# A change to a kernel

A Trainium2 kernel in raw Bass. Each change is traced through the code before it is run; then its result is given, and at the end why.

## The inputs

From the reference program:

~~~python
D_MODEL = 2048
BATCH = 1
SEQ = 256
DEPTH = 2
MIX = D_MODEL
HALF = MIX // 2
HEAD_DIM = 128
N_HEADS = HALF // HEAD_DIM
POOL_WINDOWS = (2, 4, 8, 16)
POOL_GROUPS = len(POOL_WINDOWS)
POOL_GW = HALF // POOL_GROUPS
MOBA_BLOCK = 256
MOBA_TOPK = 3
MOBA_Q_CHUNK = 64
DSA_TOPK_MAX = 256
DSA_IDX_HEADS = 8
DSA_IDX_DIM = 64
DSA_Q_CHUNK = 128
CONV_WIDTH = 31
N_EVEN = (DEPTH + 1) // 2
N_ODD = DEPTH // 2
EVEN_WIDTHS = (HALF, HALF, HALF, HALF, MIX)
EVEN_IN = 4 * HALF + MIX
ODD_WIDTHS = (HALF, HALF, HALF, DSA_IDX_HEADS * DSA_IDX_DIM, DSA_IDX_HEADS, DSA_IDX_DIM, HALF, HALF, MIX)
ODD_IN = 5 * HALF + DSA_IDX_HEADS * DSA_IDX_DIM + DSA_IDX_HEADS + DSA_IDX_DIM + MIX
EPS = 1e-6
NEG_INF = -1e30
kernel_name = 'hybrid_pool_moba_dsa_conformer_trunk'
_drawn_inputs = setup_inputs
def setup_inputs(seed: int = 0) -> dict:
    key = jax.random.key(seed)
    ks = jax.random.split(key, 18)
    f32 = jnp.float32
    def nrm(k, shape, s):
        return jax.random.normal(k, shape, f32) * s
    return {
        'x': nrm(ks[0], (BATCH, SEQ, D_MODEL), 1.0),
        'c': nrm(ks[1], (BATCH, D_MODEL), 1.0),
        'norm_g': 1.0 + nrm(ks[2], (DEPTH, D_MODEL), 0.02),
        'ada_w': nrm(ks[3], (DEPTH, D_MODEL, 3 * D_MODEL), 0.5 * D_MODEL ** -0.5),
        'ada_b': nrm(ks[4], (DEPTH, 3 * D_MODEL), 0.02),
        'w_out': nrm(ks[5], (DEPTH, MIX, D_MODEL), MIX ** -0.5),
        'ev_w_in': nrm(ks[6], (N_EVEN, D_MODEL, EVEN_IN), D_MODEL ** -0.5),
        'pool_w': nrm(ks[7], (N_EVEN, POOL_GROUPS, POOL_GW, POOL_GW), POOL_GW ** -0.5),
        'pool_scale': 1.0 + nrm(ks[8], (N_EVEN, HALF), 0.1),
        'moba_qn': 1.0 + nrm(ks[9], (N_EVEN, HEAD_DIM), 0.02),
        'moba_kn': 1.0 + nrm(ks[10], (N_EVEN, HEAD_DIM), 0.02),
        'od_w_in': nrm(ks[11], (N_ODD, D_MODEL, ODD_IN), D_MODEL ** -0.5),
        'dsa_qn': 1.0 + nrm(ks[12], (N_ODD, HEAD_DIM), 0.02),
        'dsa_kn': 1.0 + nrm(ks[13], (N_ODD, HEAD_DIM), 0.02),
        'conv_w': nrm(ks[14], (N_ODD, CONV_WIDTH, HALF), CONV_WIDTH ** -0.5),
        'conv_b': nrm(ks[15], (N_ODD, HALF), 0.02),
        'conv_ln_g': 1.0 + nrm(ks[16], (N_ODD, HALF), 0.02),
        'conv_ln_b': nrm(ks[17], (N_ODD, HALF), 0.02),
    }
def setup_inputs(seed=0):
    import zlib
    import numpy as np
    out = dict(_drawn_inputs(seed))
    spreads = {}
    factors = {'norm_g': 5.089,
     'ada_b': 2.986,
     'pool_scale': 3.602,
     'moba_qn': 8.0,
     'moba_kn': 8.0,
     'dsa_qn': 8.0,
     'dsa_kn': 8.0,
     'conv_b': 8.0,
     'conv_ln_g': 8.0,
     'conv_ln_b': 8.0}
    for name, (base, spread) in spreads.items():
        noise = np.random.default_rng([zlib.crc32(name.encode()), seed]).standard_normal(out[name].shape)
        drawn = base * np.exp(spread * noise) if base else spread * noise
        out[name] = __import__('jax').numpy.asarray(drawn.astype(out[name].dtype))
    for name, factor in factors.items():
        out[name] = (out[name] * factor).astype(out[name].dtype)
    return out
~~~

## The kernel

This version passes the check below. Parts that the changes do not touch are left out, as marked.

~~~python
from contextlib import ExitStack
import concourse.bass as bass
from concourse import mybir
F32 = mybir.dt.float32
F32R = mybir.dt.float32r
ALU = mybir.AluOpType
ACT = mybir.ActivationFunctionType
AX_X = mybir.AxisListType.X
P = 128
D_MODEL = 2048
SEQ = 256
HALF = D_MODEL // 2
KC = D_MODEL // P
HC = HALF // P
QT = SEQ // P
# ... lines 16 to 19 left out
IDX_HEADS = 8
IDX_DIM = 64
CONV_WIDTH = 31
PAD = CONV_WIDTH - 1
KEYS = P + SEQ
U0, Q0, V0, G0, O0 = 0, 8, 24, 32, 48
AB1, QI1, KW1, Q1, V1, G1, O1 = 64, 80, 84, 85, 101, 109, 125
N_SLABS = 141
AHEAD = 2
K0, K1 = Q0 + 8, Q1 + 8
PIECE = 1024
UNITS = D_MODEL // P
GROUP = 4
# ... lines 33 to 43 stand in the diff
def wide_done(i):
    return 2 * (i + 1) + 4
C_C = 0
C_NORM = C_C + KC
C_ADAB = C_NORM + 2 * KC
C_PSC = C_ADAB + len(PIECES) * HC
C_QK = C_PSC + HC
C_CW = C_QK + 4
C_CB = C_CW + HC * CONV_WIDTH
# ... lines 53 to 58 stand in the diff
    first = 4 * UNITS
    for w0, w1, rate in UNIT_RATES:
# ... lines 61 to 67 left out
    for w0, w1, taps in ((72, 86, 7), (86, 94, 8), (94, 98, 3), (98, 101, 8), (101, 102, 4), (102, 104, 7),
                         (104, 106, 4), (106, 110, 6)):
# ... lines 70 to 75 left out
def build(nc, xT, params, pool_w, w_slabs, ada_units, x1_dram, outT):
    ctx = ExitStack()
    with ctx:
        def sb(name, shape, dt=F32):
            return ctx.enter_context(nc.sbuf_tensor(name, shape, dt))
        def sem(name):
            return ctx.enter_context(nc.semaphore(name))
        raw = sb("raw", [P, 4, 8, P])
# ... lines 84 to 90 stand in the diff
            pre = early.enter_context(nc.sbuf_tensor("pre", [P, RING - 4, PIECE], F32))
        both_g = sb("both_g", [P, KC, 2, SEQ], F32R)
        ghi, glo = both_g[:, :, 0, :], both_g[:, :, 1, :]
        X = sb("X", [P, KC, SEQ])
        V = sb("V", [P, QT, HALF])
        Y = sb("Y", [P, HC, SEQ])
        U = sb("U", [P, HC, PAD + SEQ])
        T = sb("T", [P, 2, SEQ])
        SG = sb("SG", [P, 2, SEQ])
# ... lines 100 to 105 left out
        ident = sb("ident", [P, P])
        ones = sb("ones", [P, P])
        QI = sb("QI", [P, IDX_HEADS // 2, SEQ])
        KW = sb("KW", [P, SEQ])
        KI = sb("KI", [P, SEQ])
        par = sb("par", [P, N_PAR])
        cact = sb("cact", [P, KC])
# ... lines 113 to 118 stand in the diff
        nm = sb("nm", [P, 2, QT])
        ls = sb("ls", [P, 2, QT])
# ... lines 121 to 128 left out
        psum = [ctx.enter_context(nc.psum_tensor(f"bank{i}", [P, 512], F32)) for i in range(8)]
        Z, S, PT, O, M, XB = psum[0:2], psum[2:4], psum[4], psum[5], psum[6], psum[7]
# ... lines 131 to 137 left out
        x_in = [sem(f"x_in{i}") for i in range(2)]
        raw_in = [sem(f"raw_in{i}") for i in range(4)]
        wide_in = [sem(f"wide_in{i}") for i in range(4)]
        ada_in = [sem(f"ada_in{i}") for i in range(RING)]
        hi_done = sem("hi_done")
        lo_done = sem("lo_done")
# ... lines 144 to 152 stand in the diff
        pool_self = sem("pool_self")
        dve_seq = sem("dve_seq")
# ... lines 155 to 163 left out
        q_read = sem("q_read")
# ... lines 165 to 169 left out
        qk_stat = sem("qk_stat")
# ... lines 171 to 174 left out
        gain_ready = sem("gain_ready")
# ... lines 176 to 182 left out
        pv_done, o_copied = sem("pv_done"), sem("o_copied")
# ... lines 184 to 192 left out
        def run(eng, w0, w1, step):
            with eng.Fori(0, (w1 - w0) // 2) as t:
                step(w0, t)
                step(w0 + 1, t)
            if (w1 - w0) % 2:
                step(w1 - 1, None)
        def now(w, t):
            return w if t is None else w + 2 * t
        def unit_slot(n):
            return n % RING if n < FIRST else n % 4
        def unit_uses(n, t):
            uses = n // RING + 1 if n < FIRST else -(-FIRST // RING) + (n - FIRST) // 4 + 1
            return uses if t is None else uses + t
        def unit_at(n):
            slot = unit_slot(n)
            return ada[:, slot, :] if slot < 4 else pre[:, slot - 4, :]
# ... lines 209 to 213 left out
        def x_written(eng, layer, count):
            last = (O0, O1)[layer] + count - 1
# ... lines 216 to 222 stand in the diff
            return w // 2 if t is None else w // 2 + t
        def wide_tiles(i):
# ... lines 225 to 227 left out
        def load_wide(eng, i):
            if i >= 4:
# ... lines 230 to 237 stand in the diff
                if w >= UNSPLIT + 2:
                    eng.wait_ge(lo_done, 2 * now(w, t) + half + 1)
                elif not half:
                    eng.wait_ge(pe_half, wide_done(w - 4))
# ... lines 242 to 252 left out
        def _(sp):
            sp.sem_inc(lo_done, 4 + 2 * UNSPLIT)
            sp.sem_inc(ada_done, 4)
            sp.dma_start(par[:], params).then_inc(par_in, 16)
            def load_units(n, count, t):
                for u in range(count):
                    unit = n + u if t is None else n + u + 4 * t
                    if n >= FIRST:
                        sp.wait_ge(ada_done, unit + 1)
                    elif unit >= RING:
# ... lines 263 to 301 stand in the diff
                    run(sp, w0, w1, step)
            for j in range(KC - 4, KC):
                w = O1 + j
                sp.wait_ge(z_free[w % 2], w // 2 + 2)
                sp.dma_start(outT[:, j:j + 1, :], X[:, j:j + 1, :]).then_inc(last_store, 16)
            sp.wait_ge(last_store, 4 * 16)
        @block.gpsimd
        def _(pool):
            n = [0]
            def own(ins):
# ... lines 312 to 319 stand in the diff
            pool.affine_select(out=ident[:], in_=ident[:], compare_op=ALU.not_equal, fill=1.0, base=0,
                               pattern=[[-1, P]], channel_multiplier=1).then_inc(const, 1)
            pool.memset(U[:, :, 0:PAD], 0.0).then_inc(const, 1)
            pool.iota(rc[:], pattern=[[1, 16]], base=1, channel_multiplier=0,
                      allow_small_or_imprecise_dtypes=True).then_inc(const, 1)
            for c0, c1, q0 in ((0, P, 0), (P, KEYS, P)):
                own(pool.iota(D[:, c0:c1], pattern=[[1, c1 - c0]], base=-q0, channel_multiplier=-1,
# ... lines 327 to 335 stand in the diff
                own(pool.partition_all_reduce(squared, squared, P, bass.bass_isa.ReduceOp.add))
                for q in range(QT):
                    pool.dma_start(qsum[:, q, w - Q1:w - Q1 + 1], squared[0:1, q * P:(q + 1) * P])\
                        .then_inc(q_sum[w % 2], 16)
            def slopes(layer, heads=range(HC)):
                mask = D if layer == 0 else MK
                for h in heads:
                    a = HC * layer + h
                    if a >= 2:
                        pool.wait_ge(s_added, a - 1)
                    pool.tensor_scalar(DS[:, a % 2, :], mask[:], 2.0 ** -(h + 1), None, ALU.mult)\
                        .then_inc(ds_ready, 1)
# ... lines 348 to 359 left out
            def add_square(j):
# ... lines 361 to 365 left out
                pool.sem_inc(stat_done, 1)
            def store_x(layer, m):
# ... lines 368 to 385 stand in the diff
            for c0, c1, q0 in ((0, P, 0), (P, KEYS, P)):
# ... lines 387 to 404 stand in the diff
                q_stats(w)
            pool.wait_ge(mask_ready, 1)
# ... lines 407 to 418 left out
        def _(act):
# ... lines 420 to 426 left out
            def hi(w, t, halves=(0, 1)):
                for half in halves:
                    slot = half_slot(w, half)
                    act.wait_ge(raw_in[slot], 16 * half_uses(w, half, t))
                    if w >= UNSPLIT + 2:
                        act.wait_ge(pe_half, 2 * now(w, t) + half + 1)
                    act.activation(whi[:, slot], raw[:, slot], ACT.Copy).then_inc(hi_done, 1)
# ... lines 434 to 438 left out
            def square_x(i, j):
                if i >= 2:
                    act.wait_ge(stat_done, i - 1)
                act.activation(T[:, i % 2, :], X[:, j, :], ACT.Square).then_inc(sq_done, 1)
            def full_h(chunks):
                for j in chunks:
                    col = shift_col(0, j)
                    act.wait_ge(xr_done, j + 1)
                    act.activation(X[:, j, :], X[:, j, :], ACT.Identity, bias=mod[:, col:col + 1])\
                       .then_inc(h_done, 1)
                    act.wait_ge(h_done, j + 1)
                    act.activation(hhi[:, j, :], X[:, j, :], ACT.Copy).then_inc(hhi_done, 1)
# ... lines 451 to 456 left out
            def step_qk(w, t, q0, kind, layer):
                hi(w + AHEAD, t)
                evict_qk(w, t, q0, kind, layer)
            def evict_qk(w, t, q0, kind, layer):
                product(w, t)
                gain = qgain[:, layer:layer + 1] if kind == "q" else 1.0
                act.activation(X[:, bass.ds(now(w, t) - q0, 1), :].rearrange("p a t -> p (a t)"),
                               Z[w % 2][:, 0:SEQ], ACT.Copy, scale=gain)
                if layer and w - q0 >= 2:
                    act.wait_ge(q_sum[w % 2], 16 * QT * ((w - q0) // 2))
                act.activation(T[:, w % 2, :], Z[w % 2][:, 0:SEQ], ACT.Square).then_inc(z_free[w % 2], 1)
# ... lines 468 to 504 left out
            def attend(layer, i):
# ... lines 506 to 526 left out
                if 0 <= i + 1 < HC:
                    col = C_QK + 2 * layer + 1
# ... lines 529 to 538 left out
            def pool_evict(g):
                act.wait_ge(pool_mm, g + 1)
                for o in range(2):
                    j = 2 * g + o
                    act.activation(Y[:, j, :], PT[:, o * SEQ:(o + 1) * SEQ], ACT.Copy,
                                   scale=par[:, C_PSC + j:C_PSC + j + 1]).then_inc(pool_out, 1)
# ... lines 545 to 547 left out
            act.activation(ctmp[:], par[:, C_C:C_C + KC], ACT.Exp, scale=-1.0).then_inc(cexp, 1)
            for l in range(2):
                own(act.activation(qgain[:, l:l + 1], par[:, C_QK + 2 * l:C_QK + 2 * l + 1], ACT.Copy,
                                   scale=float(P) ** -0.5))
# ... lines 552 to 593 stand in the diff
                    evict_v(w, V0, 0)
# ... lines 595 to 721 left out
        def _(pe):
# ... lines 723 to 725 left out
            def keep_warm(count, out=PT[:, 0:P]):
                for _ in range(count):
                    mm(out, ones[:], ident[:], start=True, stop=True)
# ... lines 729 to 765 left out
            def wide_chunk(layer, w0, c):
# ... lines 767 to 777 left out
                for s in range(count):
                    half, k = (count * c + s) // 8, (count * c + s) % 8
                    last = mm(wide(s), whi[:, half_slot(w0, half), k, :], hlo[:, c, :], start=False,
# ... lines 781 to 783 left out
            def unsplit_chunk(c):
                pe.wait_ge(h_done, c + 1)
                for s in range(WIDE[0]):
# ... lines 787 to 789 left out
                    last = mm(wide(s), wide_tiles(i)[:, k, :], X[:, c, :], start=(c == 0 and s % 2 == 0),
# ... lines 791 to 793 left out
            def slab_h(w, t):
                slab(w, t, hhi, hlo)
            def slab_g(w, t):
                slab(w, t, ghi, glo)
# ... lines 798 to 802 left out
            def x_stat(i, runtime=None):
                pe.wait_ge(sq_done, (i if runtime is None else runtime) + 1)
                by_token(M, T[:, i % 2, :], i % KC == 0, i % KC == KC - 1).then_inc(stat_done, 1)
            def spread_token(i):
                pe.wait_ge(diag_ready, i + 1)
# ... lines 808 to 835 stand in the diff
                pe.wait_ge(d_ready, g + 1)
# ... lines 837 to 868 left out
            def attend(layer, v0, w):
# ... lines 870 to 900 left out
                if 0 <= i - 2 < HC:
                    a, h = HC * layer + i - 2, i - 2
# ... lines 903 to 909 stand in the diff
                    mm(O[:, P:SEQ], V[:, 1, h * P:(h + 1) * P], PTs[:, a % 2, SEQ:KEYS],
                       start=False, stop=True).then_inc(pv_done, 1)
            def logits(hh):
                c, p0 = hh // 2, IDX_DIM * (hh % 2)
                keys = KW if p0 == 0 else KI
                if hh == 0:
                    pe.wait_ge(z_free[KW1 % 2], KW1 // 2 + 2)
# ... lines 917 to 921 left out
                mm(S[hh % 2][:, 0:P], QI[p0:p0 + IDX_DIM, c, 0:P], keys[p0:p0 + IDX_DIM, 0:P],
# ... lines 923 to 995 stand in the diff
                    slab_h(w, None)
# ... lines 997 to 1025 stand in the diff
            slab_h(85, None)
            pe.wait_ge(z_free[KW1 % 2], KW1 // 2 + 2)
# ... lines 1028 to 1037 left out
            for w in range(V1, 117):
# ... lines 1039 to 1048 left out
                if w == 110:
                    pe.wait_ge(conv_seq, N_TAPS)
                    for j in range(HC):
                        ins = mm(XB[:, 0:SEQ], ones[:], Y[:, j, :], start=(j == 0), stop=(j == HC - 1))
# ... lines 1053 to 1065 stand in the diff
            def seq(ins):
                n[0] += 1
                ins.then_inc(dve_seq, 1)
            def settle():
                dve.wait_ge(dve_seq, n[0])
            def lo(w, t, halves=(0, 1)):
                for half in halves:
                    s = half_slot(w, half)
# ... lines 1074 to 1112 stand in the diff
                scales = mod[:, p * HC + 4 * h0:p * HC + 4 * h1].rearrange("p (h c) -> p h c", c=4)[:, :, 0:2]
                out, gain = (a.rearrange("p (h c) -> p h c", c=2) for a in (
                    hgain[:, j:j + 2 * (h1 - h0)], par[:, col:col + 2 * (h1 - h0)]))
                return dve.scalar_tensor_tensor(out, scales, 1.0, gain, ALU.add, ALU.mult)
            def make_gain(layer, g, h0=0):
                dve.wait_ge(mod_done, H_PIECE[layer][g] + 1)
                gain_cols(layer, g, h0, 2).then_inc(gain_ready, 1)
# ... lines 1120 to 1137 left out
            def token_diag():
                for q in range(QT):
# ... lines 1140 to 1147 stand in the diff
                dve.scalar_tensor_tensor(X[:, j, :], X[:, j, :], hgain[:, j:j + 1], factors,
                                         ALU.mult, ALU.mult).then_inc(xr_done, 1)
            def lower_h(layer, j):
                col = shift_col(layer, j)
# ... lines 1152 to 1200 left out
            def pool_branch(g):
# ... lines 1202 to 1218 left out
                for c in range(2):
                    ins = dve.tensor_tensor(d[:, c, 0:win], src[:, c, 16:16 + win], u[:, c, 16:16 + win],
# ... lines 1221 to 1225 left out
            def attend(layer, i):
                if 0 <= i < HC:
# ... lines 1228 to 1232 left out
                    for q, (c0, c1) in enumerate(((0, P), (P, KEYS))):
                        ins = dve.scalar_tensor_tensor(SP[:, a % 2, c0:c1], S[a % 2][:, c0:c1],
# ... lines 1235 to 1264 left out
            def conv(w):
                for j, k in plan.get(w, ()):
# ... lines 1267 to 1271 left out
                    else:
                        dve.wait_ge(conv_seq, taps[0] - 1)
                        ins = dve.scalar_tensor_tensor(Y[:, j, :], U[:, j, k:k + SEQ], par[:, wcol:wcol + 1],
# ... lines 1275 to 1278 left out
            seq(dve.tensor_scalar(ctmp[:], ctmp[:], 1.0, None, ALU.add))
            settle()
# ... lines 1281 to 1357 stand in the diff
                divide(layer, i - 1)
                if w == v0:
                    if layer:
                        for home in range(2):
                            dve.wait_ge(q_sum[home], 16 * QT * HC // 2)
                    else:
                        dve.wait_ge(qk_stat, HC)
# ... lines 1365 to 1368 left out
                    dve.sem_inc(rr_ready, 1)
# ... lines 1370 to 1372 left out
                if w > g0:
                    split_gated(w - 1, None, g0, layer)
# ... lines 1375 to 1382 stand in the diff
                    plain(w, t)
                    split_gated(w - 1, t, g0, layer)
# ... lines 1385 to 1392 stand in the diff
                    last = w + AHEAD >= N_SLABS
                    if not last:
# ... lines 1395 to 1401 left out
            dve.wait_ge(mod_done, GATE[0] + 1)
            dve.wait_ge(xr_in[0], 16)
            step_o(O0, 0)(48, None)
# ... lines 1405 to 1411 stand in the diff
            dve.wait_ge(mod_done, GATE[0] + 2)
# ... lines 1413 to 1426 left out
            rsqrt(2, QT, M[:, 0:QT], D_MODEL)
# ... lines 1428 to 1434 stand in the diff
            units(64, None)
            make_h(1, range(4, 8))
            lo(66, None)
            units(65, None)
            lo(67, None)
# ... lines 1440 to 1448 stand in the diff
            units(68, None)
# ... lines 1450 to 1535 left out
            split_gated(O1 - 1, None, G1, 1)
# ... lines 1537 to 1547 stand in the diff
                else:
                    step_o(O1, 1)(w0, None)
# ... lines 1550 to 1554 left out
def kernel(**inputs):
# ... lines 1556 to 1561 left out
    def cols(v):
# ... lines 1563 to 1578 left out
    def wide(first):
        return first.transpose(2, 0, 1, 3).reshape(len(first), KC, P, P).transpose(0, 2, 1, 3)
# ... lines 1581 to 1583 left out
    def piece(a, kind, layer, n):
        if kind == "gate":
            return a[layer][..., 2 * D_MODEL + PIECE * n:2 * D_MODEL + PIECE * (n + 1)]
        parts = []
# ... lines 1588 to 1598 stand in the diff
           cols(inputs["dsa_qn"]), cols(inputs["dsa_kn"]),
# ... lines 1600 to 1617 left out
~~~

## The check

Each version is built for the chip and then run in the instruction-level simulator with its race detector on. The run must end, and the outputs must be finite and agree with the reference within bounds. A version can fail by a data race, a semaphore race, a deadlock, NaN or inf, wrong values, a read of memory that it has not written, or a refusal by the build. The simulator fills memory that was never written with NaN and refuses most reads of bytes that still belong to an earlier tile.

## Change 1, to the kernel above

~~~diff
--- before.py
+++ after.py
@@ -33,11 +33,12 @@
 FIRST = 4 * UNITS
 PIECES = [("h", 0, 0), ("h", 0, 1), ("h", 0, 2), ("h", 0, 3), ("h", 1, 0), ("h", 1, 1), ("gate", 0, 0),
           ("gate", 0, 1), ("h", 1, 2), ("h", 1, 3), ("gate", 1, 0), ("gate", 1, 1)]
-UNIT_RATES = ((10, 34, 2), (34, 37, 1), (37, 38, 2), (38, 43, 1), (43, 44, 2), (44, 46, 1), (46, 57, 2),
-              (57, 58, 1), (58, 61, 2), (61, 62, 1), (62, 70, 1), (70, 72, 2), (110, 111, 2), (112, 113, 2), (115, 117, 1), (121, 125, 1), (125, 132, 2))
+UNIT_RATES = ((14, 34, 2), (34, 37, 1), (37, 39, 2), (39, 40, 1), (40, 41, 2), (41, 42, 1), (42, 45, 2), (45, 46, 1),
+              (46, 62, 2), (62, 70, 1), (70, 72, 2), (110, 111, 2), (112, 113, 2), (115, 117, 1), (121, 125, 1),
+              (125, 132, 2))
 H_PIECE = {0: (0, 1, 2, 3), 1: (4, 5, 8, 9)}
 GATE = {0: 6, 1: 10}
-WIDE = (12, 8)
+WIDE = (16, 8)
 UNSPLIT = WIDE[0]
 RING = 12
 TILES = KC
@@ -53,6 +54,12 @@
 C_LG = C_CB + HC
 C_LB = C_LG + HC
 N_PAR = C_LB + HC
+def unit_part(unit):
+    p, u = unit // UNITS, unit % UNITS
+    if unit < FIRST:
+        q = u // 4
+        return HC * p + 4 * (q // 2) + q % 2 + 2 * (u % 2), u % 4 // 2
+    return HC * p + u // 2, u % 2
 def shift_col(layer, j):
     return HC * H_PIECE[layer][j // GROUP] + 4 * (j % GROUP // 2) + 2 + j % 2
 def units_at(w):
@@ -84,7 +91,7 @@
         whi = sb("whi", [P, 4, 8, P], F32R)
         wlo = sb("wlo", [P, 4, 8, P], F32R)
         ada = sb("ada", [P, 4, PIECE])
-        acc = sb("acc", [P, 2, PIECE])
+        crow = sb("crow", [P, D_MODEL])
         hhi = sb("hhi", [P, KC, SEQ], F32R)
         hlo = sb("hlo", [P, KC, SEQ], F32R)
         with ExitStack() as early:
@@ -113,6 +120,7 @@
         tab = sb("tab", [P, 1])
         ctmp = sb("ctmp", [P, KC])
         mod = sb("mod", [P, len(PIECES) * HC])
+        part = sb("part", [P, len(PIECES) * HC])
         hgain = sb("hgain", [P, KC])
         st = sb("st", [P, 5, 2 * KC])
         rr = sb("rr", [P, 2 * KC])
@@ -144,9 +152,7 @@
         pe_half = sem("pe_half")
         z_free = [sem(f"z_free{i}") for i in range(2)]
         ada_done = sem("ada_done")
-        acc_zero = sem("acc_zero")
-        mod_sum = sem("mod_sum")
-        half_sum = sem("half_sum")
+        c_diag, c_mm, c_row = sem("c_diag"), sem("c_mm"), sem("c_row")
         mod_done = sem("mod_done")
         cexp = sem("cexp")
         const = sem("const")
@@ -216,7 +222,13 @@
             for w in (last - 1, last):
                 eng.wait_ge(z_free[w % 2], w // 2 + 2)
         def wide(s):
-            return (Z[0], Z[1], S[0], S[1], PT, XB)[s // 2][:, s % 2 * SEQ:(s % 2 + 1) * SEQ]
+            return (Z[0], Z[1], S[0], S[1], PT, XB, M, O)[s // 2][:, s % 2 * SEQ:(s % 2 + 1) * SEQ]
+        def wide_head(n):
+            return (4, 5, 0, 1, 2, 3, 6, 7)[n]
+        def wide_square(n):
+            return (QI[:, n, :] if n < 4 else T[:, n - 4, :]) if n < 6 else (KW, KI)[n - 6][:]
+        def c_part(k):
+            return U[:, k // 2, PAD + P * (k % 2):PAD + P * (k % 2 + 1)]
         def flat(ap):
             return ap.rearrange("p a t -> p (a t)")
         def bank_uses(w, t):
@@ -230,8 +242,6 @@
                 eng.wait_ge(pe_half, wide_done(i - 4))
             eng.dma_start(wide_tiles(i), w_slabs[i:i + 1].rearrange("a p k n -> p (a k) n"))\
                .then_inc(wide_in[i % 4], 16)
-        def sums(p, j):
-            return M if p < 2 and j >= HC // 2 else O
         def load_slab(eng, w, t):
             for half in range(2):
                 slot = half_slot(w, half)
@@ -263,39 +273,19 @@
                         sp.wait_ge(ada_done, unit - RING + 5)
                     sp.dma_start(unit_at(n + u), ada_units[bass.ds(unit, 1)].rearrange("a p n -> p (a n)"))\
                       .then_inc(ada_in[unit_slot(n + u)], 16)
-            def load_halves(p, first, last):
-                for n in range(first, last):
-                    unit, half, u = UNITS * p + n, n // 8, n % 8
-                    sp.wait_ge(ada_done, unit - RING + 5)
-                    sp.dma_start(unit_at(unit).rearrange("p (a n) -> p a n", a=2),
-                                 ada_units[UNITS * p + 2 * u:UNITS * p + 2 * u + 2, :,
-                                           PIECE // 2 * half:PIECE // 2 * (half + 1)]
-                                 .rearrange("a p n -> p a n")).then_inc(ada_in[unit_slot(unit)], 16)
-            load_units(0, 4, None)
-            for part in range(2):
-                sp.dma_start(X[:, HC * part:HC * (part + 1), :], xT[:, HC * part:HC * (part + 1), :])\
-                  .then_inc(x_in[part], 16)
-            load_units(4, UNITS - 4, None)
-            load_wide(sp, 0)
-            load_units(UNITS, 3, None)
-            load_wide(sp, 1)
-            load_units(UNITS + 3, 4, None)
-            load_wide(sp, 2)
-            load_units(UNITS + 7, 9, None)
-            load_wide(sp, 3)
-            for i, first, last in ((4, 0, 3), (5, 3, 8), (6, 8, 11), (7, 11, 13), (8, 13, 16)):
-                load_halves(2, first, last)
-                load_wide(sp, i)
-            for i, first, last in ((9, 0, 8), (10, 8, 12), (11, 12, 16)):
-                load_units(3 * UNITS + first, last - first, None)
-                load_wide(sp, i)
+            for half in range(2):
+                sp.dma_start(X[:, HC * half:HC * (half + 1), :], xT[:, HC * half:HC * (half + 1), :])\
+                  .then_inc(x_in[half], 16)
+            for c in range(KC):
+                load_units(4 * c, 4, None)
+                load_wide(sp, c)
             def step(w, t):
                 load_slab(sp, w + AHEAD, t)
                 load_units(*units_at(w), t)
-            for w0, w1 in ((10, 14), (14, 22), (22, 34), (34, 48), (48, 62), (62, 72),
+            for w0, w1 in ((14, 16), (16, 22), (22, 34), (34, 48), (48, 62), (62, 72),
                            (72, 91), (91, 99), (99, 110), (110, 125), (125, 131),
                            (131, 132), (132, N_SLABS - AHEAD)):
-                if w0 in (10, 34, 48, 62, 110, 131):
+                if w0 in (14, 34, 48, 62, 110, 131):
                     for w in range(w0, w1):
                         step(w, None)
                 else:
@@ -312,8 +302,6 @@
                 n[0] += 1
                 ins.then_inc(pool_self, 1)
                 pool.wait_ge(pool_self, n[0])
-            pool.memset(acc[:, 0, :], 0.0).then_inc(acc_zero, 1)
-            pool.memset(acc[:, 1, :], 0.0).then_inc(acc_zero, 1)
             pool.memset(tab[:], 1.0).then_inc(const, 1)
             pool.memset(ones[:], 1.0).then_inc(const, 1)
             own(pool.memset(ident[:], 0.0))
@@ -327,9 +315,6 @@
                               allow_small_or_imprecise_dtypes=True))
                 own(pool.affine_select(out=D[:, c0:c1], in_=D[:, c0:c1], compare_op=ALU.is_ge, fill=-BIG,
                                        base=q0, pattern=[[-1, c1 - c0]], channel_multiplier=1))
-            def clear(piece):
-                pool.wait_ge(mod_sum, piece - 1)
-                pool.memset(acc[:, piece % 2, :], 0.0).then_inc(acc_zero, 1)
             def q_stats(w):
                 squared = T[:, w % 2, :]
                 pool.wait_ge(z_free[w % 2], w // 2 + 2)
@@ -368,18 +353,11 @@
                 x_written(pool, layer, 4 * (m + 1))
                 pool.dma_start((x1_dram if layer == 0 else outT)[:, 4 * m:4 * m + 4, :],
                                X[:, 4 * m:4 * m + 4, :]).then_inc(store[m], 16)
-            clear(2)
-            clear(3)
-            clear(4)
-            clear(5)
             pool.wait_ge(pe_half, wide_done(UNSPLIT - 2))
             pool.dma_start(PW, pool_w).then_inc(pw_in, 16)
-            clear(6)
             load_x(0, 0)
             load_x(0, 1)
-            slopes(0, range(0, 2))
-            clear(7)
-            slopes(0, range(2, HC))
+            slopes(0)
             load_x(0, 2)
             load_x(0, 3)
             own(pool.memset(PTs[:, 0, :], 0.0))
@@ -387,18 +365,14 @@
                 pool.affine_select(out=PTs[:, 0, c0:c1], in_=PTs[:, 0, c0:c1], compare_op=ALU.is_ge,
                                    fill=NEG_INF, base=q0, pattern=[[-1, c1 - c0]],
                                    channel_multiplier=1).then_inc(cm_ready, 1)
-            clear(8)
             pool.wait_ge(pt_done, HC)
             add_square(0)
             add_square(1)
-            clear(9)
             for m in range(3):
                 for j in range(4 * m + 2, 4 * m + 6):
                     add_square(j)
                 store_x(0, m)
-            clear(10)
             store_x(0, 3)
-            clear(11)
             pool.wait_ge(z_free[KW1 % 2], KW1 // 2 + 2)
             pool.dma_start(KI[IDX_DIM:2 * IDX_DIM, :], KW[0:IDX_DIM, :]).then_inc(ki_in, 16)
             for w in range(Q1, K1):
@@ -552,42 +526,45 @@
             act.activation(lnh[:], par[:, C_LG:C_LG + 2 * HC], ACT.Copy, scale=0.5).then_inc(act_seq, 1)
             n[0] += 1
             act.wait_ge(const, 1)
+            act.wait_ge(x_in[0], 16)
+            square_x(0, 0)
+            square_x(1, 1)
+            for b in range(4):
+                act.wait_ge(c_mm, b + 1)
+                act.activation(crow[:, 512 * b:512 * (b + 1)], (Z[0], Z[1], S[0], S[1])[b][:], ACT.Copy)\
+                   .then_inc(c_row, 1)
             warm(ACT.Sqrt)
-            for j in range(KC):
-                if j % HC == 0:
-                    act.wait_ge(x_in[j // HC], 16)
+            for j in range(2, KC):
+                if j == HC:
+                    act.wait_ge(x_in[1], 16)
                 square_x(j, j)
             root(0, QT)
             act.wait_ge(spread, 1)
             act.activation(DS[:, 0, 0:SEQ], XB[:, 0:SEQ], ACT.Copy).then_inc(r_copied, 1)
-            full_h(range(0, 14))
-            hi(12, None)
-            full_h(range(14, KC))
-            act.wait_ge(pe_half, 2 * WIDE[0] + 4)
+            full_h(range(KC))
+            hi(UNSPLIT, None)
+            act.wait_ge(pe_half, wide_done(UNSPLIT - 1))
             act.wait_ge(hlo_done, KC)
-            for s in range(8):
+            def evict_u(s):
                 read = act.activation(U[:, s, PAD:PAD + SEQ], wide(s), ACT.Copy)
                 if s < 4:
-                    read.then_inc(z_free[s // 2], 3)
+                    read.then_inc(z_free[s // 2], UNSPLIT // 4)
                 else:
                     read.then_inc(s_read, 1)
-                if s == 1:
-                    hi(13, None)
-            for i in range(4):
+            for s in range(4):
+                evict_u(s)
+            hi(UNSPLIT + 1, None)
+            for s in range(4, 8):
+                evict_u(s)
+            for n in range(HC):
+                i = wide_head(n)
                 act.activation(X[:, i, :], wide(8 + i), ACT.Copy, scale=qgain[:, 0:1])
-                act.activation((T, SG)[i // 2][:, i % 2, :], wide(8 + i), ACT.Square).then_inc(q_read, 1)
-            hi(14, None)
-            act.wait_ge(qk_stat, 4)
-            evict_qk(12, None, Q0, "q", 0)
-            step_qk(13, None, Q0, "q", 0)
-            step_qk(14, None, Q0, "q", 0)
-            pool_evict(0)
-            step_qk(15, None, Q0, "q", 0)
+                act.activation(wide_square(n), wide(8 + i), ACT.Square).then_inc(q_read, 1)
             for w in range(K0, V0):
                 hi(w + AHEAD, None)
                 evict_k(w, K0)
-                if w < K0 + 2:
-                    pool_evict(w - K0 + 1)
+                if w in (17, 19, 21):
+                    pool_evict((w - 17) // 2)
             for w in range(V0, G0 + 5):
                 hi(w + AHEAD, None)
                 if w < G0:
@@ -808,28 +785,14 @@
                 for q in range(QT):
                     ins = mm(XB[:, q * P:(q + 1) * P], ones[:], KD[:, q, :], start=True, stop=True)
                 ins.then_inc(spread, 1)
-            def reduce_part(p, j, half=False):
-                if j == 0 and not half:
-                    pe.wait_ge(ada_done, UNITS * (p + 1) + 4)
-                    if p >= 1:
-                        pe.wait_ge(mod_done, p)
-                    if p >= 6:
-                        pe.wait_ge(o_copied, HC if p < 10 else 2 * HC)
-                ins = mm(sums(p, j)[:, j:j + 1], acc[:, p % 2, j * P:(j + 1) * P], ones[:, 0:1], start=True, stop=True)
-                if j == HC - 1:
-                    ins.then_inc(mod_sum, 1)
-                return ins
-            def reduce_piece(p):
-                for j in range(HC):
-                    reduce_part(p, j)
-            def with_piece(p):
-                return lambda c: c < HC and reduce_part(p, c)
-            def qk_stats(w, t, q0):
-                pe.wait_ge(z_free[w % 2], bank_uses(w, t) + 2)
-                for q in range(QT):
-                    ins = mm(M[:, bass.ds(q * KC + now(w, t) - q0, 1)], T[:, w % 2, q * P:(q + 1) * P],
-                             ones[:, 0:1], start=True, stop=True)
-                ins.then_inc(qk_stat, 1)
+            def wide_stats(first, last):
+                pe.wait_ge(q_read, last)
+                for n in range(first, last):
+                    i = wide_head(n)
+                    for q in range(QT):
+                        ins = mm(M[:, q * KC + i:q * KC + i + 1], wide_square(n)[:, q * P:(q + 1) * P],
+                                 ones[:, 0:1], start=True, stop=True)
+                    ins.then_inc(qk_stat, 1)
             def pool_product(g):
                 if g == 0:
                     pe.wait_ge(pw_in, 16)
@@ -903,7 +866,6 @@
                     pe.wait_ge(pt_copied, a + 1)
                     b = (v0 + h // 2) % 2
                     pe.wait_ge(z_free[b], (v0 + 1 - b) // 2 + 1 + 2 * (h // 4 + 1))
-                    pe.wait_ge(mod_done, 6 if layer == 0 else 10)
                     if a:
                         pe.wait_ge(o_copied, a)
                     mm(O[:, 0:SEQ], V[:, 0, h * P:(h + 1) * P], PTs[:, a % 2, 0:SEQ], start=True, stop=False)
@@ -923,73 +885,27 @@
                    start=True, stop=True)
                 mm(S[hh % 2][:, P:KEYS], QI[p0:p0 + IDX_DIM, c, P:SEQ], keys[p0:p0 + IDX_DIM, :],
                    start=True, stop=True).then_inc(logit, 1)
-            pe.wait_ge(const, 3)
+            for b in range(4):
+                pe.wait_ge(c_diag, 4 * (b + 1))
+                for k in range(4):
+                    ins = mm((Z[0], Z[1], S[0], S[1])[b][:, P * k:P * (k + 1)], ones[:], c_part(4 * b + k),
+                             start=True, stop=True)
+                ins.then_inc(c_mm, 1)
             for i in range(KC):
                 x_stat(i)
             spread_token(0)
-            def warm_until(units, last):
-                for u in range(units, last + 1):
-                    pe.wait_ge(ada_done, u + 4)
-                    keep_warm(4, O[:, SEQ:SEQ + P])
-            halved = (2, 3)
-            def reduce_half(p, half):
-                pe.wait_ge(ada_done, UNITS * p + 8 * (half + 1) + 4 if p in halved else UNITS * (p + 1) + 4)
-                if not half and p:
-                    pe.wait_ge(mod_done, p)
-                for j in range(4 * half, 4 * half + 4):
-                    ins = reduce_part(p, j, half=True)
-                if not half:
-                    ins.then_inc(half_sum, 1)
-            for c in range(12):
-                p = c // GROUP
-                if c % GROUP == 0 and p not in halved:
-                    if p:
-                        warm_until(UNITS + 13, UNITS + 15)
-                    else:
-                        warm_until(11, 15)
-                    reduce_half(p, 0)
-                    reduce_half(p, 1)
-                if c % GROUP == GROUP - 1 and p + 1 in halved:
-                    reduce_half(p + 1, 0)
-                if c % GROUP == 1 and p in halved:
-                    reduce_half(p, 1)
+            keep_warm(10)
+            for c in range(KC):
                 unsplit_chunk(c)
-            unsplit_chunk(12)
-            unsplit_chunk(13)
-            pe.wait_ge(ada_done, UNITS * 4 + 4)
-            for j in range(4, HC):
-                reduce_part(3, j)
-            keep_warm(6, M[:, 0:P])
-            unsplit_chunk(14)
-            unsplit_chunk(15)
-            def slab_stat(q0):
-                def step(w, t):
-                    slab_h(w, t)
-                    qk_stats(w - 1, t, q0)
-                return step
-            slab_h(12, None)
-            for i in range(4):
-                pe.wait_ge(q_read, i + 1)
-                for q in range(QT):
-                    ins = mm(M[:, q * KC + i:q * KC + i + 1], (T, SG)[i // 2][:, i % 2, q * P:(q + 1) * P],
-                             ones[:, 0:1], start=True, stop=True)
-                ins.then_inc(qk_stat, 1)
-            slab_h(13, None)
-            qk_stats(12, None, Q0)
-            slab_stat(Q0)(14, None)
-            pool_product(0)
-            slab_stat(Q0)(15, None)
             for w in range(K0, V0):
                 slab_v(w, K0, keys=True)
-                if w == K0:
-                    qk_stats(w - 1, None, Q0)
-                if w < K0 + 2:
-                    pool_product(w - K0 + 1)
-                if w == 20:
-                    reduce_piece(4)
+                if w == 17:
+                    wide_stats(0, 4)
+                if w == 18:
+                    wide_stats(4, HC)
+                if w in (17, 19, 21):
+                    pool_product((w - 17) // 2)
             for w in range(V0, G0 + 5):
-                if w == V0 + 4:
-                    reduce_piece(5)
                 if w < G0:
                     slab_v(w, V0)
                 else:
@@ -997,29 +913,20 @@
                 if w == V0:
                     pool_product(3)
                 attend(0, V0, w)
-            run(pe, 37, 42, slab_h)
-            slab(42, None, hhi, hlo, between=with_piece(6))
-            run(pe, 43, O0, slab_h)
+            run(pe, 37, O0, slab_h)
             pe.wait_ge(glo_done, KC - 2)
             slab(48, None, ghi, glo, KC)
-            slab_g(49, None)
-            slab(50, None, ghi, glo, between=with_piece(7))
-            run(pe, 51, AB1, slab_g)
+            run(pe, 49, AB1, slab_g)
             pe.wait_ge(stat_done, 2 * KC - 2)
             by_token(M, squares, True, False)
             x_stat(2 * KC - 2)
-            for j in range(4):
-                reduce_part(8, j)
+            keep_warm(3)
             x_stat(2 * KC - 1)
-            for j in range(4, HC):
-                reduce_part(8, j)
-            keep_warm(4)
+            keep_warm(7)
             spread_token(1)
             keep_warm(6)
             pe.wait_ge(s_added, HC)
             for c in range(KC):
-                if c == 2 * GROUP:
-                    reduce_piece(9)
                 wide_chunk(1, AB1, c)
             run(pe, AB1 + WIDE[1], KW1, slab_h)
             slab_h(KW1, None)
@@ -1053,13 +960,10 @@
                     ins.then_inc(mean_mm, 1)
                 if w == 114:
                     spread_token(2)
-            run(pe, 117, 124, slab_h)
-            slab(124, None, hhi, hlo, between=with_piece(10))
+            run(pe, 117, O1, slab_h)
             pe.wait_ge(glo_done, 2 * KC - 2)
             slab_both(125, None, 2 * KC)
-            run(pe, 126, 133, slab_both)
-            slab_both(133, None, between=with_piece(11))
-            run(pe, 134, N_SLABS, slab_both)
+            run(pe, 126, N_SLABS, slab_both)
         @block.vector
         def _(dve):
             n = [0]
@@ -1074,39 +978,38 @@
                     dve.wait_ge(hi_done, 2 * now(w, t) + half + 1)
                     dve.tensor_tensor(wlo[:, s], raw[:, s], whi[:, s].bitcast(F32), ALU.subtract)\
                         .then_inc(lo_done, 1)
-            def add_units(first, count, t):
-                for u in range(count):
-                    unit = first + u if t is None else first + u + 4 * t
-                    p = first // UNITS
-                    k = unit - UNITS * p
-                    dve.wait_ge(ada_in[unit_slot(first + u)], 16 * unit_uses(first + u, t))
-                    dve.wait_ge(ada_done, unit + 4)
-                    dve.scalar_tensor_tensor(acc[:, p % 2, :], unit_at(first + u), cact[:, bass.ds(k, 1)],
-                                             acc[:, p % 2, :], ALU.mult, ALU.add).then_inc(ada_done, 1)
+            def multiply(unit):
+                col, half = unit_part(unit)
+                data = unit_at(unit)
+                dve.wait_ge(ada_in[unit_slot(unit)], 16 * unit_uses(unit, None))
+                dve.scalar_tensor_tensor(data, data, 1.0, crow[:, PIECE * half:PIECE * (half + 1)], ALU.mult, ALU.mult,
+                                         accum_out=(mod, part)[half][:, col:col + 1]).then_inc(ada_done, 1)
+            def finish(p):
+                cols = slice(HC * p, HC * (p + 1))
+                dve.wait_ge(ada_done, UNITS * (p + 1) + 4)
+                seq(dve.tensor_tensor(mod[:, cols], mod[:, cols], part[:, cols], ALU.add))
+                settle()
+                dve.tensor_tensor(mod[:, cols], mod[:, cols], par[:, C_ADAB + HC * p:C_ADAB + HC * (p + 1)], ALU.add)\
+                   .then_inc(mod_done, 1)
             def units(w, t):
                 first, count = units_at(w)
-                if count:
-                    if t is None and first % UNITS == 0:
-                        dve.wait_ge(acc_zero, first // UNITS + 1)
-                    add_units(first, count, t)
-            def half_units(first, count):
-                for unit in range(first, first + count):
-                    u, p, half = unit % UNITS, unit // UNITS, PIECE // 2
-                    out = acc[:, p % 2, PIECE // 2 * (u // 8):PIECE // 2 * (u // 8 + 1)]
-                    k = 2 * (u % 8)
-                    dve.wait_ge(ada_in[unit_slot(unit)], 16 * unit_uses(unit, None))
-                    dve.wait_ge(ada_done, unit + 4)
-                    seq(dve.scalar_tensor_tensor(out, unit_at(unit)[:, 0:half], cact[:, k:k + 1], out,
-                                                 ALU.mult, ALU.add))
-                    settle()
-                    dve.scalar_tensor_tensor(out, unit_at(unit)[:, half:], cact[:, k + 1:k + 2], out,
-                                             ALU.mult, ALU.add).then_inc(ada_done, 1)
-            def keep_cols(p, c0, c1):
-                return dve.tensor_tensor(mod[:, p * HC + c0:p * HC + c1], sums(p, c0)[:, c0:c1],
-                                         par[:, C_ADAB + p * HC + c0:C_ADAB + p * HC + c1], ALU.add)
-            def keep_piece(p, first=0):
-                dve.wait_ge(mod_sum, p + 1)
-                keep_cols(p, first, HC).then_inc(mod_done, 1)
+                for unit in range(first, first + count) if count else ():
+                    multiply(unit)
+                    if unit % UNITS == UNITS - 1:
+                        finish(unit // UNITS)
+            def finish_chunk(j):
+                p, q = j // GROUP, j % GROUP
+                col = HC * p + 4 * (q // 2) + q % 2
+                both, b_cols = slice(col, col + 3, 2), slice(C_ADAB + col, C_ADAB + col + 3, 2)
+                dve.wait_ge(ada_done, 4 * (j + 1) + 4)
+                seq(dve.tensor_tensor(mod[:, both], mod[:, both], part[:, both], ALU.add))
+                settle()
+                seq(dve.tensor_tensor(mod[:, both], mod[:, both], par[:, b_cols], ALU.add))
+                settle()
+                seq(dve.scalar_tensor_tensor(hgain[:, j:j + 1], mod[:, col:col + 1], 1.0,
+                                             par[:, C_NORM + j:C_NORM + j + 1], ALU.add, ALU.mult))
+                settle()
+                norm_x(0, j)
             def gain_cols(layer, g, h0, h1):
                 p, j = H_PIECE[layer][g], GROUP * g + 2 * h0
                 col = C_NORM + KC * layer + j
@@ -1140,8 +1043,8 @@
                     ins = dve.tensor_scalar(KD[:, q, :], ident[:], rr[:, q:q + 1], None, ALU.mult)
                 ins.then_inc(diag_ready, 1)
             def norm_x(layer, j):
-                if layer or j % GROUP >= 2:
-                    dve.wait_ge(gain_ready, 4 * layer + j // GROUP + 1)
+                if layer:
+                    dve.wait_ge(gain_ready, j // GROUP + 1)
                 if layer and j % 4 == 0:
                     dve.wait_ge(store[j // 4], 16)
                 factors = (DS[:, 0, 0:SEQ], XB[:, 0:SEQ])[layer]
@@ -1281,77 +1184,54 @@
             seq(dve.reciprocal(ctmp[:], ctmp[:]))
             settle()
             seq(dve.tensor_tensor(cact[:], ctmp[:], par[:, C_C:C_C + KC], ALU.mult))
+            settle()
+            dve.wait_ge(const, 3)
+            for k in range(KC):
+                dve.tensor_scalar(c_part(k), ident[:], cact[:, k:k + 1], None, ALU.mult).then_inc(c_diag, 1)
             dve.wait_ge(const, 5)
             seq(dve.reciprocal(rc[:], rc[:]))
-            settle()
-            def first_half(p):
-                dve.wait_ge(half_sum, p + 1)
-                seq(keep_cols(p, 0, 4))
-                settle()
-                seq(gain_cols(0, p, 0, 1))
-                settle()
-                norm_x(0, GROUP * p)
-                norm_x(0, GROUP * p + 1)
-            def second_half(p):
-                keep_piece(p, first=4)
-                make_gain(0, p, h0=1)
-                norm_x(0, GROUP * p + 2)
-                norm_x(0, GROUP * p + 3)
-            dve.wait_ge(acc_zero, 1)
-            add_units(0, 11, None)
+            dve.wait_ge(c_row, 2)
+            multiply(0)
+            multiply(1)
+            dve.wait_ge(c_row, 4)
+            for unit in range(2, 11):
+                multiply(unit)
             dve.wait_ge(stat_done, KC)
             rsqrt(0, QT, M[:, 0:QT], D_MODEL)
             token_diag()
-            add_units(11, 5, None)
+            multiply(11)
             dve.wait_ge(r_copied, 1)
-            first_half(0)
-            second_half(0)
-            dve.wait_ge(acc_zero, 2)
-            add_units(UNITS, 16, None)
-            dve.wait_ge(acc_zero, 3)
-            first_half(1)
-            second_half(1)
-            half_units(2 * UNITS, 8)
-            half_units(2 * UNITS + 8, 1)
-            first_half(2)
-            half_units(2 * UNITS + 9, 7)
-            dve.wait_ge(acc_zero, 4)
-            half_units(48, 1)
-            second_half(2)
-            half_units(49, 7)
-            half_units(56, 1)
-            for j in range(6):
+            for j in range(3):
+                finish_chunk(j)
+            for j in range(3, KC):
+                for unit in range(4 * j, 4 * j + 4):
+                    multiply(unit)
+                finish_chunk(j)
+                lower_h(0, j - 3)
+            dve.sem_inc(mod_done, 4)
+            for j in range(KC - 3, KC):
                 lower_h(0, j)
-            first_half(3)
-            half_units(57, 7)
-            second_half(3)
-            for j in range(6, 14):
-                lower_h(0, j)
-            lower_h(0, 14)
-            lower_h(0, 15)
             def plain(w, t):
                 lo(w + AHEAD, t, (0,))
                 units(w, t)
                 lo(w + AHEAD, t, (1,))
-            plain(10, None)
-            plain(11, None)
-            plain(12, None)
+            plain(14, None)
+            plain(15, None)
+            plain(16, None)
             dve.wait_ge(z_free[0], WIDE[0] // 2 + 1)
             pool_branch(0)
-            plain(13, None)
+            plain(17, None)
+            plain(18, None)
             dve.wait_ge(z_free[1], WIDE[0] // 2 + 1)
             pool_branch(1)
-            run(dve, 14, 16, plain)
-            plain(16, None)
+            plain(19, None)
+            plain(20, None)
             dve.wait_ge(s_read, 4)
             pool_branch(2)
-            plain(17, None)
+            plain(21, None)
             pool_branch(3)
-            dve.wait_ge(acc_zero, 6)
-            run(dve, 18, 20, plain)
-            run(dve, 20, 22, plain)
-            keep_piece(4)
-            run(dve, 22, V0, plain)
+            plain(22, None)
+            plain(23, None)
             def attention_step(w, v0, g0, layer, more=None):
                 i = w - v0 - 3
                 lo(w + AHEAD, None, (0,))
@@ -1375,8 +1255,6 @@
                 if w >= g0:
                     gate(w, None, g0, layer)
             for w in range(V0, G0 + 5):
-                if w == V0 + 5:
-                    keep_piece(5)
                 attention_step(w, V0, G0, 0)
             def step_g(g0, layer):
                 def step(w, t):
@@ -1385,8 +1263,6 @@
                     gate(w, t, g0, layer)
                 return step
             for w in range(37, O0):
-                if w == 43:
-                    keep_piece(6)
                 step_g(G0, 0)(w, None)
             def step_o(o0, layer):
                 def step(w, t):
@@ -1405,7 +1281,6 @@
             step_o(O0, 0)(49, None)
             step_o(O0, 0)(50, None)
             step_o(O0, 0)(51, None)
-            keep_piece(7)
             dve.wait_ge(xr_in[1], 16)
             for w in range(52, 56):
                 step_o(O0, 0)(w, None)
@@ -1428,7 +1303,6 @@
             token_diag()
             dve.wait_ge(spread, 2)
             make_h(1, range(0, 4))
-            keep_piece(8)
             make_gain(1, 2)
             lo(65, None, (1,))
             units(63, None)
@@ -1440,9 +1314,8 @@
             units(66, None)
             make_h(1, range(8, 12))
             lo(68, None)
-            keep_piece(9)
+            units(67, None)
             make_gain(1, 3)
-            units(67, None)
             lo(69, None)
             make_h(1, range(12, 14))
             lo(70, None)
@@ -1537,11 +1410,8 @@
             for half in range(2):
                 w0 = O1 + HC * half
                 dve.wait_ge(xr_in[2 * half], 32)
-                if not half:
-                    keep_piece(10)
                 if half:
                     lo(w0 + AHEAD, None)
-                    keep_piece(11)
                 dve.wait_ge(mod_done, GATE[1] + half + 1)
                 if half:
                     add_x(w0, None, O1, 1)
@@ -1588,11 +1458,12 @@
         for at in (GROUP * P * n, GROUP * P * n + 2 * P):
             parts += [a[layer][..., D_MODEL + at:D_MODEL + at + 2 * P], a[layer][..., at:at + 2 * P]]
         return np.concatenate(parts, axis=-1)
-    def two_rows(units):
-        return units.reshape(UNITS // 2, 2, P, 2, PIECE // 2).transpose(3, 0, 2, 1, 4).reshape(UNITS, P, PIECE)
-    pieces = [piece(inputs["ada_w"], *which).reshape(UNITS, P, PIECE) for which in PIECES]
-    pieces[3] = two_rows(pieces[3])
-    ada_units = np.concatenate(pieces)
+    def by_chunk(w):
+        return w.reshape(2, PIECE, 2, 2, 2, P).transpose(2, 4, 0, 3, 5, 1).reshape(UNITS, P, PIECE)
+    def by_column(w):
+        return w.reshape(2, PIECE, HC, P).transpose(2, 0, 3, 1).reshape(UNITS, P, PIECE)
+    pieces = [piece(inputs["ada_w"], *which).reshape(D_MODEL, PIECE) for which in PIECES]
+    ada_units = np.concatenate([(by_chunk if i < 4 else by_column)(w) for i, w in enumerate(pieces)])
     params = np.concatenate(
         [cols(inputs["c"]), cols(inputs["norm_g"])] + [cols(piece(inputs["ada_b"], *which)) for which in PIECES]
         + [cols(inputs["pool_scale"]), cols(inputs["moba_qn"]), cols(inputs["moba_kn"]),
~~~

### Trace

1. The hunks, in order.
- `UNIT_RATES` starts at slab 14, and `WIDE` becomes (16, 8), so `UNSPLIT` is 16.
- `unit_part` is new. `acc` becomes `crow` (8 KiB each) and `part` is added (96 columns, 384 bytes).
- `acc_zero`, `mod_sum` and `half_sum` go; `c_diag`, `c_mm` and `c_row` come.
- `wide` gains banks M and O. `wide_head`, `wide_square` and `c_part` are new.
- SP loads four units and one wide slab per chunk.
- Pool loses its `clear` calls.
- ACT copies `crow` and evicts eight Q heads.
- PE loses the reductions and gains `wide_stats`.
- DVE uses `multiply`, `finish` and `finish_chunk`, and `norm_x` waits on `gain_ready` only in layer 1.
- The host reorders `ada_units`.

2. Is `crow` right and written first? `c_part(k)` is `ident` scaled by `cact[:, k]`, and `ones.T @` that puts `cact[n,k]` in every partition at column 128k+n. PE waits `c_diag` 4(b+1), ACT waits `c_mm` b+1, and DVE waits `c_row` 2 for units 0 and 1 (half 0) and 4 from unit 2 (half 1). `c_part` starts at PAD, clear of Pool's memset of `U[:, :, 0:PAD]`. This closes.

3. Does the host layout match `unit_part`? `by_chunk` gives unit u = 8a+4c+2·half+b at column 4a+2b+c. `unit_part` gives q = 2a+c and column 4(q//2)+q%2+2(u%2), with half u%4//2. For unit 6: q=1, column 1, half 1; the host gives a=0, c=1, half=1, b=0, column 1. `by_column` gives u = 2·col+half, as `u // 2, u % 2`. Equal.

4. Can the startup deadlock? Unit 12 waits `ada_done` 5, which is unit 0 done. `load_wide(4)` waits `wide_done(0)` = 6, chunk 0 on PE, needing `norm_x(0,0)`, which needs only units 0 to 3. At the end, units 60 to 63 sit behind `load_wide(14)`, which waits chunk 10; DVE runs `finish_chunk(10)` long before `multiply(60)`. `unit_uses(64)` is 6+0+1 = 7, and slot 0 held units 0,12,24,36,48,60, six uses. No cycle here.

5. Are the slab counters consistent at 16? `pe_half` ends the wide part at 36 = `wide_done(15)`. `hi(18)` waits 2·18+1 = 37, the first half of slab 16. `z_free[0]` gets 4+4 = 8 from `evict_u`, and `pool_branch(0)` waits 9, counting the initial 1 implied by `w // 2 + 2`. Consistent.

6. Bank M: `rsqrt` reads it before `norm_x`, whose `xr_done` leads to `h_done`, which PE awaits before chunk 0. Later heads 4 and 5 (s=12,13) are evicted first, and `wide_stats(0,4)` waits `q_read` 4 before writing M. `pool_product(0)` follows on PE, so PT (heads 0,1) is read too. O is covered by `q_read` 8. `qk_stat` reaches 8. This closes.

7. DS[:, 0] is a question. `slopes(0)` writes it with no wait for a=0. Formerly `clear(6)` waited `mod_sum` 5, after all layer-0 `norm_x` reads. Now the printed wait is `wide_done(14)`, chunk 14, which does not cover the DVE read in `norm_x(0, 15)`. The body of `load_x`, called in between, is left out, so this stays possible, not proven.

8. Do the unit rates cover all twelve pieces? There are 192 units, 64 loaded before slab 14, so the table must hand out 128. The old table: 48, 51, 53, 58, 60, 62, 84, 85, 91, 92, 100, 104, 106, 108, 110, 114, 128. It does.

9. The new table by cumulative count:
- (14,34,2) gives 40; (34,37,1) 43; (37,39,2) 47; (39,40,1) 48.
- (40,41,2) 50; (41,42,1) 51; (42,45,2) 57; (45,46,1) 58.
- (46,62,2) 90; (62,70,1) 98; (70,72,2) 102.
- (110,111,2) 104; (112,113,2) 106; (115,117,1) 108; (121,125,1) 112; (125,132,2) 126.

The total is 126, two short. The middle checks agree with the code: count 48 (piece 6) falls after slab 39, count 96 (piece 9) falls after slab 67, and the diff moves `make_gain(1, 3)` behind `units(67, None)`. Count 112 (piece 10) falls after slab 124. So the reading of the table is sound, and the last unit is 64+126-1 = 189.

10. Who needs units 190 and 191? `finish(11)` runs only on `unit % UNITS == UNITS - 1`, that is unit 191. The direct `multiply` calls cover only units below 64; unchanged left-out lines cannot name `multiply`, which is new. So `finish(11)` is never emitted. `mod_done` gets 4 from `sem_inc` and one each from `finish(4)` to `finish(10)`: 4+7 = 11.

11. The consumer: in the last loop, `dve.wait_ge(mod_done, GATE[1] + half + 1)` at half=1 is 10+1+1 = 12. The old code reached 12 through `keep_piece(11)`, which the diff removes. DVE then waits for ever, the final slabs' outputs are not produced, and SP's wait on `z_free` for the last stores is starved too.

12. Other new operands are fp32 SBUF on DVE with `accum_out` into one column; the Trainium skill describes accumulator outputs for VectorE but not which op this form reduces with. `norm_x` in layer 1 waits `gain_ready` 1 to 4, matching four `make_gain` calls, so that change closes.

13. Ranking: the missing two units make the wait for 12 unmeetable on every schedule. The DS[:, 0] overlap is only possible, since `load_x` is not printed. The forecast is a hang on DVE near slab 133.

Verdict before the run: it deadlocks (chance of passing: 4 in 100).

### Result

The version deadlocked.

~~~text
DeadlockException: Deadlock detected!
simulate(): machine quiescent with 6 timeline(s) still parked — deadlock:
  The program has branches, so an instruction said to be still to come may never run.
  Core 0: DVE is stuck at I-10043 (EventSemaphore, just before kernel.py:1097): mod_done (Sem133) is 11 and must be >= 12. Everything found on this core that adds to it has run; DVE I-9931 (TensorTensor, kernel.py:992) is the last in program order.
  Core 0: ACT is stuck at I-2767 (Activation, kernel.py:407): pe_half (Sem126) is 274 and must be >= 275. PE I-7487 (Matmult, kernel.py:735) adds 1 on each pass of its loop, and PE is stuck in that loop at I-10218; 5 more instructions would add to it.
  Core 0: SP is stuck at I-10164 (FusedRegOps, just before kernel.py:260): lo_done (Sem125) is 276 and must be >= 277. DVE I-10048 (TensorTensor, kernel.py:979) would add 1, but comes 3 instructions after I-10043, where DVE is stuck; 9 more instructions would add to it.
  Core 0: PE is stuck at I-10218 (FusedRegOps, just before kernel.py:735): z_free1 (Sem128) is 67 and must be >= 68. DVE I-10046 (TensorScalarPtr, kernel.py:1099) would add 1, but comes 2 instructions after I-10043, where DVE is stuck; 3 more instructions would add to it.
  Core 0: PL is stuck at I-1253 (EventSemaphore, just before kernel.py:354): z_free1 (Sem128) is 67 and must be >= 69. DVE I-10046 (TensorScalarPtr, kernel.py:1099) would add 1, but comes 2 instructions after I-10043, where DVE is stuck; 3 more instructions would add to it.
~~~

## Trying a fix

Steps 9 to 11 found this: `UNIT_RATES` hands out 126 units, so unit 191 and `finish(11)` never come. DVE's line shows `mod_done` 11 against 12; ACT, SP, PE and PL wait behind it. Two more units are needed; slabs 115 and 116 restore the earlier counts from slab 117.

~~~diff
--- before.py
+++ after.py
@@ -35,5 +35,5 @@
           ("gate", 0, 1), ("h", 1, 2), ("h", 1, 3), ("gate", 1, 0), ("gate", 1, 1)]
 UNIT_RATES = ((14, 34, 2), (34, 37, 1), (37, 39, 2), (39, 40, 1), (40, 41, 2), (41, 42, 1), (42, 45, 2), (45, 46, 1),
-              (46, 62, 2), (62, 70, 1), (70, 72, 2), (110, 111, 2), (112, 113, 2), (115, 117, 1), (121, 125, 1),
+              (46, 62, 2), (62, 70, 1), (70, 72, 2), (110, 111, 2), (112, 113, 2), (115, 117, 2), (121, 125, 1),
               (125, 132, 2))
 H_PIECE = {0: (0, 1, 2, 3), 1: (4, 5, 8, 9)}
~~~

The counts become 102, 104, 106, 110, 114 and 128, so unit 191 falls on slab 131 and `finish(11)` raises `mod_done` to 12. SP unrolls slabs 110 to 124, and its pairs from 125 start where they did before the change. Units 170 to 173 reuse slots whose last users come at slabs 110 and 112. What remains is a hidden fault: the `DS[:, 0]` overlap of step 7, or wrong final values. Chance of passing: 84 in 100.

The patched version passed the check.

The run confirms that 128 units let the last loop end with outputs in bounds; the patched version was not run on a chip. It cures the fault, since units 190 and 191 are now loaded and multiplied, and it gives up nothing of the change beyond its rate for slabs 115 and 116. Stretching the last row to `(125, 133, 2)` would also give 128, but SP's loop bounds at 132 would have to move too.

## Why change 1 failed

The rule comes from the code's arithmetic: twelve pieces of 16 units are 192, 64 are loaded before slab 14, and the rows must deal out the rest, because `finish` is reached only at a piece's last unit. Before the change the rows summed to 128, and `keep_piece(11)` gave the last signal.

A chip would be harmed likewise: the wait can never be met, and the debugging page of the Trainium skill names unsatisfiable semaphore waits as a cause of hangs (not run).

The trace in hindsight. The outcome and cause are right. Step 9's sum decided it, with steps 10 and 11; a recount agrees.

Step 4 is false in "which needs only units 0 to 3": in DVE's program order `finish_chunk(0)` stands after `multiply(11)`, so units 0 to 11 come first. SP loads these with no unit wait, so its conclusion holds.

Step 11 is false in "SP's wait on `z_free` for the last stores is starved too": the message parks SP earlier, at its `lo_done` wait in the load of slab 138.

Step 7 rested on the left-out `load_x`. The patched version has the same `slopes(0)` and passed the race detector, which settles the doubt for that run. Step 12's open question about the accumulator is likewise answered only by that run's outputs agreeing with the reference.

To carry over. When a change moves a completion signal onto the last unit of a piece and rewrites the table that schedules the units, add up the table and compare it with pieces times units, less those loaded outside the table, then compare the signal's total with the largest value waited for.
